# A change to a kernel

A Trainium2 kernel in raw Bass. Each change is traced through the code before it is run; then its result is given, and at the end why.

## The inputs

From the reference program:

~~~python
D_MODEL = 1024
BATCH = 1
SEQ = 128
DEPTH = 1
DEC_BATCH = 1
DEC_SEQ = 512
PAST_LEN = 128
GRID_W = 64
N_HEADS = 4
D_QK = 64
D_V = 128
ATTN_W = N_HEADS * D_V
CONV_W = D_MODEL - ATTN_W
CONV_K = 3
IN_W = 3 * ATTN_W + 3 * CONV_W
N_GROUPS = 4
EXP_PER_GROUP = 4
N_EXPERTS = N_GROUPS * EXP_PER_GROUP
TOP_K = 2
D_EXPERT = 512
ROPE_BASE = 10000.0
Q_BLOCK = 128
EPS = 1e-6
kernel_name = "hymba_diffattn_shortconv_hiermoe_dit_step"
_drawn_inputs = setup_inputs
def setup_inputs(seed: int = 0) -> dict:
    key = jax.random.key(seed)
    ks = jax.random.split(key, 26)
    def nrm(k, shape, s):
        return jax.random.normal(k, shape, jnp.float32) * s
    D = D_MODEL
    return {
        "x_prompt": nrm(ks[0], (BATCH, SEQ, D), 1.0),
        "x_sample": nrm(ks[1], (DEC_BATCH, DEC_SEQ, D), 1.0),
        "cache_k": nrm(ks[2], (DEC_BATCH, DEPTH, N_HEADS, PAST_LEN, 2 * D_QK), 1.0),
        "cache_v": nrm(ks[3], (DEC_BATCH, DEPTH, N_HEADS, PAST_LEN, D_V), 1.0),
        "c": nrm(ks[4], (DEC_BATCH, D), 1.0),
        "c_ctx": nrm(ks[5], (D,), 1.0),
        "w_mod": nrm(ks[6], (DEPTH, D, 6 * D), 0.5 * D ** -0.5),
        "b_mod": nrm(ks[7], (DEPTH, 6 * D), 0.02),
        "g_pre1": 1.0 + nrm(ks[8], (DEPTH, D), 0.02),
        "g_post1": 1.0 + nrm(ks[9], (DEPTH, D), 0.02),
        "g_pre2": 1.0 + nrm(ks[10], (DEPTH, D), 0.02),
        "g_post2": 1.0 + nrm(ks[11], (DEPTH, D), 0.02),
        "w_in": nrm(ks[12], (DEPTH, D, IN_W), D ** -0.5),
        "conv_w": nrm(ks[13], (DEPTH, CONV_K, CONV_W), CONV_K ** -0.5),
        "lambda_q1": nrm(ks[14], (DEPTH, D_QK), 0.1),
        "lambda_k1": nrm(ks[15], (DEPTH, D_QK), 0.1),
        "lambda_q2": nrm(ks[16], (DEPTH, D_QK), 0.1),
        "lambda_k2": nrm(ks[17], (DEPTH, D_QK), 0.1),
        "subln_g": 1.0 + nrm(ks[18], (DEPTH, D_V), 0.02),
        "w_o": nrm(ks[19], (DEPTH, D, D), D ** -0.5),
        "w_router_group": nrm(ks[20], (DEPTH, D, N_GROUPS), D ** -0.5),
        "w_router_expert": nrm(ks[21], (DEPTH, D, N_EXPERTS), D ** -0.5),
        "w_exp_gate": nrm(ks[22], (DEPTH, N_EXPERTS, D, D_EXPERT), D ** -0.5),
        "w_exp_up": nrm(ks[23], (DEPTH, N_EXPERTS, D, D_EXPERT), D ** -0.5),
        "w_exp_down": nrm(ks[24], (DEPTH, N_EXPERTS, D_EXPERT, D), D_EXPERT ** -0.5),
    }
def setup_inputs(seed=0):
    import zlib
    import numpy as np
    out = dict(_drawn_inputs(seed))
    spreads = {}
    factors = {'g_post2': 23.811, 'lambda_q1': 10.934}
    for name, (base, spread) in spreads.items():
        noise = np.random.default_rng([zlib.crc32(name.encode()), seed]).standard_normal(out[name].shape)
        drawn = base * np.exp(spread * noise) if base else spread * noise
        out[name] = __import__('jax').numpy.asarray(drawn.astype(out[name].dtype))
    for name, factor in factors.items():
        out[name] = (out[name] * factor).astype(out[name].dtype)
    return out
~~~

## The kernel

This version passes the check below. Parts that the changes do not touch are left out, as marked.

~~~python
import itertools
import math
from contextlib import ExitStack
import concourse.bass as bass
from concourse import mybir
F32 = mybir.dt.float32
F32R = mybir.dt.float32r
I32 = mybir.dt.int32
U32 = mybir.dt.uint32
ALU = mybir.AluOpType
ACT = mybir.ActivationFunctionType
AX = mybir.AxisListType.X
P = 128
# ... lines 14 to 16 left out
TB = (L_LAT + L_CTX) // P
# ... lines 18 to 29 left out
RAW, SPLIT = 4, 8
QUARTER = 2 * N
# ... lines 32 to 39 left out
def build(nc, a):
# ... lines 41 to 50 left out
    with ctx:
# ... lines 52 to 56 left out
        spl = sb("split_ring", [P, SPLIT, 2, QUARTER], F32R)
# ... lines 58 to 64 left out
        ident = sb("ident", [P, P])
# ... lines 66 to 73 left out
        ps = ctx.enter_context(nc.psum_tensor("ps", [P, 8, N], F32))
        psf = ps[:, :, :].rearrange("p b n -> p (b n)")
# ... lines 76 to 108 left out
        logit = sb("logits", [P, TB, GROUPS + NEXP])
# ... lines 110 to 113 left out
        S = {n: sem(n) for n in ("yg1 list_mm lists_in list_ready early_ready dn_last last_rows y_mm cv_hi cv_lo "
            "stage_in cond_in vec_tr rope_in ck_in cv_in wr_in "
            "hi lo cond_rows cond_tr cond_cols sel_ready zero_pads bmod_in hf_lat hf_ctx cat_hi cat_lo xT_lo aT_lo consts rms1 xn_ready "
# ... lines 117 to 121 left out
            "wo_mm wo_ev x2s rt2s rt3s h2s h2_tr h2T_ev lg_mm "
            "count_in first_oh first_half oh_ready cum_mm steer_ready zero_src zeroed h2_out list_col "
            "xs_in0 xs_in1 xs_tr xT_act g_mm u_mm sil act_a a_tr aT_ev dn_mm o_act os_out0 os_out1 "
            "ysq yrt yout y_dma dve_chain act_chain pool_chain").split()}
        def quarters(kind, c, lo=0, hi=4):
            return [(kind, c, r) for r in range(lo, hi)]
        def half(h):
            return quarters("mod", MOD_EARLY + h // 2, 2 * (h % 2), 2 * (h % 2) + 2)
# ... lines 130 to 132 left out
        SPLITS = {2: quarters("in", 1, 0, 1), 3: quarters("in", 1, 1, 3), 4: quarters("in", 1, 3, 4)}
        for i in range(4):
            SPLITS[5 + i] = quarters("in", 2, i, i + 1)
            SPLITS[10 + i] = quarters("conv", 0, i, i + 1)
        STEP_SPLITS = {}
        for u, item, lo, hi in ((0, ("conv", 1), 0, 2), (1, ("conv", 1), 2, 4), (2, ("conv", 2), 0, 2), (3, ("conv", 2), 2, 3),
# ... lines 139 to 141 left out
            STEP_SPLITS[u] = quarters(*item, lo, hi)
        ring = quarters("in", 0)
# ... lines 144 to 160 left out
        def weight(n, k, c, lo=0, hi=N):
            o = (k % 2) * N
            return spl[:, (4 * n + k // 2) % SPLIT, c, o + lo:o + hi]
        def conv_weight(n, k, c, part):
            o = (k % 2) * 3 * P + part * P
            return spl[:, (4 * n + k // 2) % SPLIT, c, o:o + P]
# ... lines 167 to 189 left out
        pt_ps = psf[:, 2048:2688]
# ... lines 191 to 211 left out
        h2T = [qkv[:, 6144:7168], qkv[:, 7168:8192]]
        def lin(tile, a, b):
            i, c = tile
            return a * c + b if i is None else i * (2 * a) + (a * c + b)
        def pos(tile, j, r):
            return 12 * tile[1] - 4 + 4 * j + r + (4 if tile[0] is None and tile[1] == 0 else 0)
        def moe_split_slot(tile, j, r):
            return (PRE_S + pos(tile, j, r)) % SPLIT
        def moe_raw(tile, j, r):
            n = pos(tile, j, r) % MOE_RAW
            if n < 4:
                return qkv[:, 2048 + 1024 * n:3072 + 1024 * n]
            if n < 8:
                return raw[:, n - 4, :]
            o = (0, 1024, 6144, 7168)[n - 8]
            return qkv[:, o:o + 1024]
        def moe_sem(tile, j, r):
            n = pos(tile, j, r) % MOE_RAW
            return rawl[n - 4] if 4 <= n < 8 else rawl[RAW + (n if n < 4 else n - 4)]
        def moe_lo(tile, j, r):
            n = PRE_S + pos(tile, j, r) + 1
            return n if tile[0] is None else tile[0] * 24 + n
        def moe_loaded(tile, j, r):
            n = pos(tile, j, r)
            v = (raw_count[n % MOE_RAW - 4] if 4 <= n % MOE_RAW < 8 else 0) + 16 * (n // MOE_RAW + 1)
            return v if tile[0] is None else tile[0] * 32 + v
# ... lines 238 to 254 left out
        LAST_BANKS = (0, 2, 6, 4, 0)
# ... lines 256 to 279 left out
        def _(sp):
# ... lines 281 to 341 left out
            def expert_quarters(tile, j, src, e):
                for r in range(4):
                    out = moe_raw(tile, j, r)
                    n = pos(tile, j, r)
                    if tile[0] is None and n < MOE_RAW:
                        if n == 4:
                            sp.wait_ge(S["h2s"], TB)
                        elif n == 10:
                            sp.wait_ge(S["lg_mm"], TB)
                    else:
                        v = PRE_S + n - MOE_RAW + 1
                        sp.wait_ge(S["lo"], v if tile[0] is None else tile[0] * 24 + v)
                    rows = slice(2 * r, 2 * r + 2)
                    if src is w_ed:
# ... lines 356 to 358 left out
                    sp.dma_start(out, src[e, :, rows, :].rearrange("a p k n -> p (a k) n")
                                 ).then_inc(moe_sem(tile, j, r), 16)
            def expert_of(tile):
                if tile[0] is None:
                    return slice(tile[1], tile[1] + 1)
                e = sp.value_load(steer[0:1, bass.ds(lin(tile, 1, 0), 1)], min_val=0, max_val=NEXP - 1)
# ... lines 365 to 389 left out
        def _(pool):
            pool.memset(ident[:, :], 0.0).then_inc(S["pool_chain"], 1)
# ... lines 392 to 399 left out
            pool.affine_select(out=ident[:, :], in_=ident[:, :], compare_op=ALU.not_equal, fill=1.0, base=0,
# ... lines 401 to 415 left out
            def stage_mod(c):
                brow, grow, _ = mod_mem(c)
# ... lines 418 to 447 left out
            def next_rows(tile):
                p = tile[1] % 2
                pool.wait_ge(S["xs_tr"], lin(tile, 1, -1))
                pool.wait_ge(S["list_col"], lin(tile, 2, -5))
                pool.tensor_tensor(rows_now[:, p:p + 1], lists[:, bass.ds(lin(tile, 1, 0), 1)], lists[:, 0:1], ALU.add).then_inc(S["list_col"], 1)
                pool.wait_ge(S["list_col"], lin(tile, 2, -4))
# ... lines 454 to 466 left out
            pool.wait_ge(S["xs_tr"], lin((rest, 2), 1, 1))
# ... lines 468 to 479 left out
        def _(act):
# ... lines 481 to 499 left out
            def split_hi(item):
# ... lines 501 to 511 left out
                nc.scalar.copy(spl[:, (4 * n + r) % SPLIT, 0, 0:m], raw[:, q % RAW, 0:m]).then_inc(S["hi"], 1)
# ... lines 513 to 518 left out
            def h_chunk(k):
# ... lines 520 to 527 left out
                nc.scalar.copy(hS[:, 0, k, :], hf_rows(k)).then_inc(S["hT_lat"], 1)
# ... lines 529 to 538 left out
            def mod_rows_out(c):
# ... lines 540 to 542 left out
                nc.scalar.copy(rows_late[c % 2], ps[:, mod_bank(c), :]).then_inc(S["mod_ev"], 1)
# ... lines 544 to 547 left out
            def k_out(g):
                act.wait_ge(S["qk_tr"], g + 1)
                b = g - TB + 1 if g < 2 * TB else 0
                nc.scalar.copy(kT[:, :, b * P:(b + 1) * P], ps[:, 4 + g % 2, :].rearrange("p (h t) -> p h t", h=H)).then_inc(S["qkT"], 1)
            def v_out(b):
                act.wait_ge(S["z_mm"], 2 * TB + b + 1)
                nc.scalar.copy(V[:, b + 1, :], ps[:, (2 * TB + b) % 2, :]).then_inc(S["v_done"], 1)
            split_hi(SPLITS[2][0])
            for g in range(3, 3 * TB):
# ... lines 557 to 563 left out
                elif g == 5:
                    q_out(2)
                    q_out(3)
                elif g == 6:
                    q_out(4)
                elif 7 <= g <= 12:
# ... lines 570 to 580 left out
            def exps(u):
                nk = keys_of(u)
                for c in range(2):
# ... lines 584 to 587 left out
                        act.wait_ge(S["p_ready"], u)
                    out = (p_mem[u % 2], e2_mem)[c]
                    nc.scalar.activation(out[:, 0:nk], psf[:, SC[c]:SC[c] + nk], ACT.Exp, bias=nm[:, u % 2, c:c + 1],
                                         accum_out=sm[:, u, c:c + 1]).then_inc(S[f"exp{c}"], 1)
            def pt_out(u):
                act.wait_ge(S["p_tr"], u + 1)
                if u >= 1:
                    act.wait_ge(S["pv_mm"], u)
                nk = keys_of(u)
                nc.scalar.copy(pt_mem[:, 0:nk], pt_ps[:, 0:nk]).then_inc(S["pt_act"], 1)
            def o_out(u):
                h, i = UNITS[u]
                act.wait_ge(S["pv_mm"], u + 1)
                if i >= 1 and h == 0:
                    act.wait_ge(S["o_tr"], i)
                nc.scalar.activation(catT[:, BLOCKS[i], h, :], o_ps, ACT.Square, accum_out=oss[:, u:u + 1])
                nc.scalar.copy(o_rows[:, h, :], o_ps).then_inc(S["o_evac"], 1)
            def o_root(i):
                act.wait_ge(S["o_var"], i + 1)
                nc.scalar.activation(rto, vv, ACT.Sqrt).then_inc(S["o_root"], 1)
            def heads_out(i):
                act.wait_ge(S["o_tr"], i + 1)
                b = BLOCKS[i]
                nc.scalar.activation(h2[:, b, 0:N], pt_ps[:, 0:N], ACT.Identity, scale=subg).then_inc(S["o_cat"], 1)
            def conv_out(g):
                cb = g // 3
                act.wait_ge(S["conv_mm"], g + 1)
                if g == 0:
                    act.wait_ge(S["qk_tr"], 2 * TB + 1)
                else:
                    act.wait_ge(S["conv_y"], 2 * cb)
                nc.scalar.copy(Cst[:, 0:LOW], ps[:, CONV_BANK, 0:LOW])
                nc.scalar.copy(Cst[:, LOW:TOK], ps[:, CONV_BANK + 1, 0:HIGH]).then_inc(S["conv_c"], 1)
            def cat_hi(i):
                act.wait_ge(S["o_cat"], i + 1)
                act.wait_ge(S["conv_mm"], 12)
                b = BLOCKS[i]
                nc.scalar.copy(hs[:, 0, b * D:b * D + N], h2[:, b, 0:N]).then_inc(S["cat_hi"], 1)
            def conv_hi(i):
                act.wait_ge(S["conv_y"], 8)
                b = BLOCKS[i]
                nc.scalar.copy(hs[:, 0, b * D + N:(b + 1) * D], h2[:, b, N:D]).then_inc(S["cv_hi"], 1)
            def mixer_square(i):
                b = BLOCKS[i]
                banks = WO_BANK[i] * N
                act.wait_ge(S["wo_mm"], i + 1)
                link(nc.scalar.activation(h2[:, b, :], psf[:, banks:banks + D], ACT.Square, accum_out=ss2[:, b:b + 1]))
                if i < 2:
                    nc.scalar.copy(h2[:, b, :], psf[:, banks:banks + D]).then_inc(S["wo_ev"], 1)
            def mixer_root(i):
                b = BLOCKS[i]
                nc.scalar.activation(rt2[:, b:b + 1], ss2[:, b:b + 1], ACT.Sqrt, bias=epsc, scale=1.0 / D).then_inc(S["rt2s"], 1)
            def x2_square(i):
                b = BLOCKS[i]
                act.wait_ge(S["x2s"], i + 1)
                link(nc.scalar.activation(h2[:, b, :], x[:, b, :], ACT.Square, accum_out=ss3[:, b:b + 1]))
                nc.scalar.activation(rt3[:, b:b + 1], ss3[:, b:b + 1], ACT.Sqrt, bias=epsc, scale=1.0 / D).then_inc(S["rt3s"], 1)
            def h2T_out(i):
                act.wait_ge(S["h2_tr"], i + 1)
# ... lines 647 to 654 stand in the diff
                    conv_out(u)
                if u == 14:
                    mixer_square(0)
                elif u == 17:
                    mixer_square(1)
                for item in STEP_SPLITS.get(u, ()):
                    split_hi(item)
                pt_out(u)
                if u < LAST:
                    exps(u + 1)
                if u == 14:
                    mixer_root(0)
                elif u == 17:
                    mixer_root(1)
                elif u == 15:
                    x2_square(0)
                elif u == 18:
                    x2_square(1)
                if u == 11:
                    cat_hi(0)
                    conv_hi(0)
                    cat_hi(1)
                elif u == 12:
                    conv_hi(1)
                    conv_hi(2)
                elif u == 13:
                    conv_hi(3)
                elif u == 14:
                    conv_hi(4)
                o_out(u)
                if u % H == 0 and u > 0:
                    heads_out(u // H - 1)
                if u == 13:
                    cat_hi(2)
                elif u == 16:
                    cat_hi(3)
                if u % H == H - 1:
                    o_root(u // H)
            heads_out(TB - 1)
            cat_hi(TB - 1)
            mixer_square(2)
            mixer_root(2)
            x2_square(2)
            h2T_out(0)
            h2T_out(1)
            mixer_square(3)
            mixer_root(3)
            h2T_out(2)
# ... lines 703 to 722 stand in the diff
            split_expert((None, 0), 1)
            def xT_hi(tile):
                for b in range(2):
                    if tile[0] is None and tile[1] == 0 and b == 0:
                        act.wait_ge(S["first_half"], 1)
                    else:
                        act.wait_ge(S["xs_tr"], lin(tile, 1, 1))
                    nc.scalar.copy(hs[:, 0, b * N:(b + 1) * N], ps[:, 2 + b, :]).then_inc(S["xT_act"], 1)
            def aT_hi(tile):
                act.wait_ge(S["a_tr"], lin(tile, 1, 1))
                nc.scalar.copy(hs[:, 0, 1024:1536], ps[:, 4, :]).then_inc(S["aT_ev"], 1)
            def out_rows(tile):
                p = tile[1] % 2
                act.wait_ge(S["dn_mm"], lin(tile, 4, 4))
                i, c = tile
                act.wait_ge(S[f"os_out{p}"], 16 * (c // 2) + 16 if i is None else 16 * i + (16 * (c // 2) + 16))
                nc.scalar.copy(ostage[p], psf[:, 2560:3584]).then_inc(S["o_act"], 1)
                act.wait_ge(S["o_act"], lin(tile, 1, 1))
                at = lin(tile, P, 0)
                dst = os_d[at:at + P, :] if i is None else os_d[bass.ds(at, P), :]
                act.dma_start(dst, ostage[p]).then_inc(S[f"os_out{p}"], 16)
            def gate_act(tile):
                act.wait_ge(S["g_mm"], lin(tile, 4, 4))
                if tile[0] is not None or tile[1] > 0:
                    act.wait_ge(S["act_a"], lin(tile, 1, 0))
                nc.scalar.activation(sil, ps[:, 0, :], ACT.Silu).then_inc(S["sil"], 1)
            def expert_tile(tile):
                if tile[0] is not None:
                    split_expert(tile, 0)
                aT_hi((tile[0], tile[1] - 1))
                if tile[0] is not None:
                    out_rows((tile[0], tile[1] - 2))
                split_expert(tile, 1)
                gate_act(tile)
                split_expert(tile, 2)
                xT_hi((tile[0], tile[1] + 1))
            act.wait_ge(S["steer_ready"], 1)
            xT_hi((None, 0))
            split_expert((None, 1), 0)
            act.wait_ge(S["steer_ready"], 1)
            gate_act((None, 0))
            xT_hi((None, 1))
            expert_tile((None, 1))
            later = act.value_load(steer[0:1, 30:31], min_val=NEXP // 2 - 1, max_val=MAX_PAIRS - 1)
            with act.Fori(0, later) as i:
                expert_tile((i, 2))
                expert_tile((i, 3))
            split_expert((later, 2), 0)
            aT_hi((later, 1))
            out_rows((later, 0))
            def gated_row(b):
                act.wait_ge(gathered[b], 32)
                nc.scalar.activation(yg(b, 1), yg(b, 1), ACT.Identity, scale=gate[:, 1, b:b + 1]).then_inc(S["yg1"], 1)
            def row_square(b):
                y = psf[:, LAST_BANKS[b] * N:LAST_BANKS[b] * N + D]
                act.wait_ge(S["y_mm"], b + 1)
                link(nc.scalar.activation(yg(b, 1), y, ACT.Square, accum_out=ss4[:, b:b + 1]))
                nc.scalar.activation(rt4[:, b:b + 1], ss4[:, b:b + 1], ACT.Sqrt, bias=epsc, scale=1.0 / D).then_inc(S["yrt"], 1)
            for b in range(TB):
# ... lines 782 to 789 left out
        def _(dve):
# ... lines 791 to 797 left out
            nc.vector.reduce_sum(sel[:, :], ident[:, :].rearrange("p (j m) -> p m j", j=4)[:, 0:2, :], axis=AX).then_inc(S["sel_ready"], 1)
# ... lines 799 to 810 left out
            def split_lo(item):
# ... lines 812 to 815 left out
                dve.wait_ge(S["hi"], 4 * n + r + 1)
                tt(spl[:, slot, 1, 0:m], raw[:, rslot, 0:m], spl[:, slot, 0, 0:m].bitcast(F32), ALU.subtract).then_inc(S["lo"], 1)
# ... lines 818 to 916 left out
            for g in range(3, 3 * TB):
# ... lines 918 to 920 left out
                elif g == 4:
                    rope_rows(2)
                    rope_rows(3)
                elif g <= 2 * TB:
# ... lines 925 to 936 left out
            def maxes(u):
                nk = keys_of(u)
                for c in range(2):
                    dve.wait_ge(S["s_mm"], 2 * u + c + 1)
                    nc.vector.reduce_max(nm[:, u % 2, c:c + 1], psf[:, SC[c]:SC[c] + nk], axis=AX, negate=True).then_inc(S["neg_max"], 1)
# ... lines 942 to 985 left out
            def mixer_add(i):
                b = BLOCKS[i]
                c = 1 if b == CTX else 0
                banks = WO_BANK[i] * N
                rows = h2[:, b, :] if i < 2 else psf[:, banks:banks + D]
                dve.wait_ge(S["gate1_in"], 32)
                dve.wait_ge(x_again[b], 16)
                dve.wait_ge(S["rt2s"], i + 1)
                link(nc.vector.reciprocal(rs2[:, b:b + 1], rt2[:, b:b + 1]))
                link(stt(h2[:, b, :], rows, rs2[:, b:b + 1], gate1[:, c, :], ALU.mult, ALU.mult))
                tt(x[:, b, :], x[:, b, :], h2[:, b, :], ALU.add).then_inc(S["x2s"], 1)
            def second_norm(i):
                b = BLOCKS[i]
                c = 1 if b == CTX else 0
                dve.wait_ge(S["scale2_in"], 32)
                dve.wait_ge(S["shift2_in"], 32)
                dve.wait_ge(S["rt3s"], i + 1)
                link(nc.vector.reciprocal(rs3[:, b:b + 1], rt3[:, b:b + 1]))
                link(stt(h2[:, b, :], x[:, b, :], rs3[:, b:b + 1], scale2[:, c, :], ALU.mult, ALU.mult))
                tt(h2[:, b, :], h2[:, b, :], shift2[:, c, :], ALU.add).then_inc(S["h2s"], 1)
            maxes(0)
            combine(0)
            for u in range(LAST + 1):
                splits = STEP_SPLITS.get(u, ())
                if u < 12 and u % 3 == 1:
                    conv_gate(u // 3)
                elif u < 12 and u % 3 == 2:
                    conv_out(u // 3)
                if u < LAST:
                    maxes(u + 1)
                for item in splits[0:1]:
                    split_lo(item)
                if u < LAST:
                    combine(u + 1)
                if u < 12 and u % 3 == 1:
                    conv_taps(u // 3)
                if u == 11:
                    cat_lo(0)
                    conv_lo(0)
                    cat_lo(1)
                elif u == 12:
                    conv_lo(1)
                    conv_lo(2)
                elif u == 13:
                    conv_lo(3)
                    cat_lo(2)
                elif u == 14:
                    conv_lo(4)
                for item in splits[1:]:
                    split_lo(item)
                if u == 14:
                    mixer_add(0)
                elif u == 15:
                    second_norm(0)
                elif u == 16:
                    cat_lo(3)
                elif u == 17:
                    mixer_add(1)
                elif u == 18:
                    second_norm(1)
                if u % H == H - 1:
# ... lines 1047 to 1061 stand in the diff
            dve.wait_ge(S["consts"], 9)
            link(ts(rw["io8"], iota[:, 0:16], -1.0, 16.0, ALU.mult, ALU.add))
            link(ts(rw["e128"], iota[:, 0:16], float(P), None, ALU.mult))
            link(ts(rw["c15"], rw["e128"], -1.0, float((NEXP - 1) * P), ALU.mult, ALU.add))
            link(nc.vector.memset(rw["A"][:, 80:96], 0.0))
            dve.wait_ge(S["lg_mm"], TB)
            link(nc.vector.tensor_copy(logit[:, :, :], ps[:, 5, 0:TB * 20].rearrange("p (b n) -> p b n", b=TB)))
            def ranked(n):
                return rw["io8"][:, 0:n].rearrange("p (o n) -> p o n", o=1).broadcast_to([P, TB, n])
            def first_max(out, vals, m, n):
                link(nc.vector.reduce_max(m, vals, axis=AX))
                link(tt(out, vals, bcast(m, n), ALU.is_equal))
                link(tt(out, out, ranked(n), ALU.mult))
                link(nc.vector.reduce_max(rw["f"], out, axis=AX))
                link(tt(out, out, bcast(rw["f"], n), ALU.is_equal))
            link(nc.vector.reduce_max(rw["gm"], G, axis=AX))
            link(tt(v3("dg"), G, bcast(rw["gm"], GROUPS), ALU.subtract))
            link(stt(v3("oh"), v3("dg"), 0.0, ranked(GROUPS), ALU.is_equal, ALU.mult))
            link(nc.vector.reduce_max(rw["f"], v3("oh"), axis=AX))
            link(tt(v3("oh"), v3("oh"), bcast(rw["f"], GROUPS), ALU.is_equal))
            oh4 = rw["oh"].rearrange("p (b g o) -> p b g o", b=TB, o=1).broadcast_to([P, TB, GROUPS, EPG])
            v4 = lambda ap: ap.rearrange("p b (g e) -> p b g e", g=GROUPS)
            link(ts(v4(v3("t80")), oh4, -1.0, BIG, ALU.add, ALU.mult))
            link(tt(v3("E"), E16, v3("t80"), ALU.add))
            first_max(v3("o1"), v3("E"), rw["m1"], NEXP)
            link(stt(v3("E"), v3("o1"), -4 * BIG, v3("E"), ALU.mult, ALU.add))
            first_max(v3("o2"), v3("E"), rw["m2"], NEXP)
            tt(rw["A"][:, 0:80], rw["o1"], rw["o2"], ALU.add).then_inc(S["oh_ready"], 1)
            tt(rw["d2"], rw["m2"], rw["m1"], ALU.subtract).then_inc(S["oh_ready"], 1)
            dve.wait_ge(S["exp0"], len(UNITS) + 2)
            link(nc.vector.reduce_sum(rw["sg"], v3("eg"), axis=AX))
            link(nc.vector.reciprocal(rw["ps"], rw["sg"]))
            link(ts(rw["m1"], rw["e2"], 1.0, None, ALU.add))
            link(nc.vector.reciprocal(rw["m2"], rw["m1"]))
            link(tt(gate[:, 0, :], rw["m2"], rw["ps"], ALU.mult))
            link(tt(gate[:, 1, :], gate[:, 0, :], rw["e2"], ALU.mult))
            dve.wait_ge(S["cum_mm"], 1)
            link(nc.vector.tensor_copy(v3("R"), ps[:, 4, 0:TB * 16].rearrange("p (b n) -> p b n", b=TB)))
            dve.wait_ge(S["count_in"], 1)
            link(stt(rw["v"], v3("R")[:, :, 0], 1.0, rw["A"][:, 0:80].rearrange("p (b n) -> p b n", b=TB)[:, :, 0], ALU.add, ALU.mult))
            for b in range(TB):
                ins = ts(oneh[:, b, :], count, rw["v"][:, b:b + 1], None, ALU.is_equal)
            ins.then_inc(S["first_oh"], 1)
            cntp = ps[:, 4, 80:96]
            link(ts(rw["nt"], cntp, float(P), None, ALU.is_gt))
            for j in range(2, 5):
                link(stt(rw["nt"], cntp, float(P * j), rw["nt"], ALU.is_gt, ALU.add))
            link(nc.vector.tensor_tensor_scan(rw["st"], ones[:, 0:16], rw["nt"], 0.0, ALU.mult, ALU.add))
            link(tt(rw["b2"], rw["st"], rw["nt"], ALU.subtract))
            link(stt(rw["b2"], rw["b2"], float(P), rw["c15"], ALU.mult, ALU.add))
            every = lambda name: rw[name].rearrange("p (o n) -> p o n", o=1).broadcast_to([P, TB, 16])
            rw["slot"] = rw["E"]
            link(tt(v3("slot"), v3("R"), every("e128"), ALU.add))
            link(stt(v3("t80"), v3("R"), float(P), every("b2"), ALU.is_ge, ALU.mult))
            link(tt(v3("slot"), v3("slot"), v3("t80"), ALU.add))
            dve.wait_ge(S["h2s"], TB)
            for j, o in enumerate(("o1", "o2")):
                link(tt(v3("t80"), v3(o), v3("slot"), ALU.mult))
                link(nc.vector.reduce_sum(rw["sl"][:, j * TB:(j + 1) * TB], v3("t80"), axis=AX))
            cmp = rw["cmp"][0:1, :].rearrange("p (t e) -> p t e", t=10)
# ... lines 1122 to 1135 left out
            def xT_lo(tile, halves=range(2)):
                for b in halves:
                    dve.wait_ge(S["xT_act"], lin(tile, 2, b + 1))
                    tt(hs[:, 1, b * N:(b + 1) * N], ps[:, 2 + b, :], hs[:, 0, b * N:(b + 1) * N].bitcast(F32),
                       ALU.subtract).then_inc(S["xT_lo"], 1)
            def aT_lo(tile):
                dve.wait_ge(S["aT_ev"], lin(tile, 1, 1))
                tt(hs[:, 1, 1024:1536], ps[:, 4, :], hs[:, 0, 1024:1536].bitcast(F32), ALU.subtract).then_inc(S["aT_lo"], 1)
            def gated(tile):
                dve.wait_ge(S["sil"], lin(tile, 1, 1))
                dve.wait_ge(S["u_mm"], lin(tile, 4, 4))
                if tile[0] is not None or tile[1] > 0:
                    dve.wait_ge(S["a_tr"], lin(tile, 1, 0))
                tt(act_rows, ps[:, 1, :], sil, ALU.mult).then_inc(S["act_a"], 1)
            def expert_tile(tile):
                if tile[0] is not None:
                    split_lo_moe(tile, 0)
                aT_lo((tile[0], tile[1] - 1))
                split_lo_moe(tile, 1)
                split_lo_moe(tile, 2)
# ... lines 1156 to 1178 left out
            split_lo_moe((None, 0), 1, (0, 1))
# ... lines 1180 to 1186 left out
            split_lo_moe((None, 0), 1, (2, 3))
            split_lo_moe((None, 1), 0)
# ... lines 1189 to 1204 left out
            split_lo_moe((later, 2), 0)
# ... lines 1206 to 1215 left out
            def row_out(b):
                c = 1 if b == CTX else 0
                y = psf[:, LAST_BANKS[b] * N:LAST_BANKS[b] * N + D]
# ... lines 1219 to 1231 left out
        def _(pe):
            mm = nc.tensor.matmul
# ... lines 1234 to 1237 left out
            def mod_early(n):
                if n >= 2:
                    pe.wait_ge(S["a1_ready"], 1)
                for k in range(KC):
# ... lines 1242 to 1247 left out
                    ins = mm(ps[g:g + 32, 4 + n % 2, :], condz[:, k, :], early_slot(j)[:, (k % 2) * N:(k % 2 + 1) * N],
# ... lines 1249 to 1251 left out
            def mod_cols(n):
                pe.wait_ge(S["mod_ev"], n + 1)
                for j in range(4):
                    ins = mm(ps[:, 4 + n % 2, 2 * j:2 * j + 2], rows_early[n % 2][:, j * P:(j + 1) * P], sel[:, :], start=True, stop=True)
                ins.then_inc(S["col_mm"], 1)
            def mod_half(h):
                c, s = MOD_EARLY + h // 2, h % 2
                if s == 0:
                    if c == MOD_EARLY:
                        pe.wait_ge(S["hf_ctx"], KC)
                    elif c == MOD_EARLY + 1:
                        pe.wait_ge(S["roped"], 1)
                    elif c >= MOD_EARLY + 2:
                        pe.wait_ge(S["mod_row"], c - MOD_EARLY - 1)
                for j in range(4):
# ... lines 1267 to 1270 left out
                    ins = mm(ps[32 * j:32 * j + 32, mod_bank(c), :], condz[:, k, :], raw[:, q % RAW, (k % 2) * N:(k % 2 + 1) * N],
# ... lines 1272 to 1274 left out
            def mod_sums(c):
                pe.wait_ge(S["mod_ev"], c + 1)
                mm(ps[0:2, mod_bank(c), :], sel[:, :], rows_late[c % 2], start=True, stop=True).then_inc(S["mod_sum"], 1)
            def ctx_transposes(f):
# ... lines 1279 to 1282 left out
                for j in range(4):
                    k = 4 * f + j
                    ins = nc.tensor.transpose(ps[:, 2, j * P:(j + 1) * P], x[:, CTX, k * P:(k + 1) * P], ident[:, :])
                ins.then_inc(S["h_trc"], 1)
            def h_transposes(k):
                if k >= 2:
                    pe.wait_ge(S["hf_lat"], k - 1)
                for b in range(4):
                    ins = nc.tensor.transpose(ps[:, k % 2, b * P:(b + 1) * P], x[:, b, k * P:(k + 1) * P], ident[:, :])
                ins.then_inc(S["h_tr"], 1)
            def z_first(k):
# ... lines 1294 to 1296 left out
                for g, bank in enumerate((3, 6, 7)):
                    for s, m in PASSES:
                        ins = mm(ps[:, bank, :], hS[:, s, k, g * P:(g + 1) * P], weight(n, k, m),
# ... lines 1300 to 1304 left out
            nc.tensor.transpose(ps[:, 7, 0:2 * KC], crow, ident[0:2 * KC, 0:2 * KC]).then_inc(S["cond_tr"], 1)
            pe.wait_ge(S["stage_in"], 16 * 7)
            nc.tensor.transpose(ps[:, 6, 0:23], vrow, ident[0:23, 0:23]).then_inc(S["vec_tr"], 1)
# ... lines 1308 to 1315 left out
            mm(ps[:, 6, 0:1], ones[0:DQ, :], lamp[0:DQ, :], start=True, stop=True)
            mm(ps[:, 3, 0:1], ones[DQ:P, :], lamp[DQ:P, :], start=True, stop=True).then_inc(S["lam_mm"], 1)
# ... lines 1318 to 1338 left out
            def transpose_rows(g):
# ... lines 1340 to 1342 left out
                for h in range(H):
                    ins = nc.tensor.transpose(ps[:, 4 + g % 2, h * P:(h + 1) * P], qr(g)[:, h * P:(h + 1) * P], ident[:, :])
                ins.then_inc(S["qk_tr"], 1)
            def transpose_cached():
                pe.wait_ge(S["ck_in"], 16)
                pe.wait_ge(S["qkT"], 2 * TB - 1)
                for h in range(H):
                    ins = nc.tensor.transpose(ps[:, 4, h * P:(h + 1) * P], ck[:, h, :], ident[:, :])
                ins.then_inc(S["qk_tr"], 1)
            def z_rows(g, halves):
# ... lines 1353 to 1356 left out
                elif g >= 2 * TB + 2:
                    pe.wait_ge(S["v_done"], g - 2 * TB - 1)
                for k in range(KC):
# ... lines 1360 to 1362 left out
                    for s, m in PASSES:
                        ins = mm(ps[:, g % 2, :], hS[:, s, k, b * P:(b + 1) * P], weight(n, k, m),
                                 start=(k == 0 and s + m == 0), stop=(k == KC - 1 and s == 1))
                ins.then_inc(S["z_mm"], 1)
            for g in range(3, 3 * TB):
# ... lines 1368 to 1376 left out
                elif g == 4:
                    transpose_rows(2)
                    transpose_rows(3)
                elif g <= 2 * TB:
                    transpose_rows(g - 1)
                elif g == 2 * TB + 1:
# ... lines 1383 to 1386 left out
            def conv_chunk(g, k):
# ... lines 1388 to 1391 left out
                elif k == 0:
                    pe.wait_ge(*((S["conv_y"], 2 * cb), (S["conv_c"], cb + 1), (S["conv_u"], 2 * cb + 2))[j])
                part_ready(n, k)
                for s, m in PASSES:
                    w = conv_weight(n, k, s, part)
                    ends = dict(start=(k == 0 and s + m == 0), stop=(k == KC - 1 and s == 1))
                    mm(ps[:, CONV_BANK, 0:LOW], w, hS[:, m, k, 0:LOW], **ends)
                    ins = mm(ps[:, CONV_BANK + 1, 0:HIGH], w, hS[:, m, k, LOW:TOK], **ends)
                if k == KC - 1:
                    ins.then_inc(S["conv_mm"], 1)
            def wo_chunk(i, j, k):
# ... lines 1403 to 1410 left out
                for kk in (k, k + 1):
                    for s, m in PASSES:
                        ins = mm(ps[:, banks + j, :], cS[:, s, b, kk, :], weight(place["o", j], kk, m),
                                 start=(kk == 0 and s + m == 0), stop=(kk == KC - 1 and s == 1))
                if j == 1 and k == KC - 2:
                    ins.then_inc(S["wo_mm"], 1)
            def scores(u):
# ... lines 1418 to 1426 left out
                if b < CTX:
                    mm(psf[:, 0:512], qa, ka[:, 0:512], start=True, stop=True)
                    mm(psf[:, 1024:1536], qb, kb[:, 0:512], start=True, stop=True)
                    mm(psf[:, 512:640], qa, ka[:, 512:640], start=True, stop=True).then_inc(S["s_mm"], 1)
                    mm(psf[:, 1536:1664], qb, kb[:, 512:640], start=True, stop=True).then_inc(S["s_mm"], 1)
                else:
                    mm(psf[:, 0:P], qa, ka[:, KEYS:KEYS + P], start=True, stop=True).then_inc(S["s_mm"], 1)
                    mm(psf[:, 1024:1024 + P], qb, kb[:, KEYS:KEYS + P], start=True, stop=True).then_inc(S["s_mm"], 1)
            def p_transposes(u):
# ... lines 1436 to 1441 left out
                for j in range(keys_of(u) // P):
                    ins = nc.tensor.transpose(pt_ps[:, j * P:(j + 1) * P], p_mem[u % 2][:, j * P:(j + 1) * P], ident[:, :])
                ins.then_inc(S["p_tr"], 1)
            def pv(u):
# ... lines 1446 to 1448 left out
                for j in range(nb):
                    kb = j if BLOCKS[i] < CTX else 5
                    ins = mm(o_ps, pt_mem[:, j * P:(j + 1) * P], V[:, kb, h * P:(h + 1) * P], start=(j == 0), stop=(j == nb - 1))
                ins.then_inc(S["pv_mm"], 1)
            def o_transposes(i):
                pe.wait_ge(S["o_norm"], i + 1)
                pe.wait_ge(S["pt_act"], min(H * (i + 1), LAST) + 1)
                for h in range(H):
                    ins = nc.tensor.transpose(pt_ps[:, h * P:(h + 1) * P], o_rows[:, h, :], ident[:, :])
                ins.then_inc(S["o_tr"], 1)
            conv, wo = iter(CONV), iter(WO)
            def conv_next(n):
                for g, k in itertools.islice(conv, n):
                    conv_chunk(g, k)
            def wo_next(n):
                for i, j, k in itertools.islice(wo, n):
                    wo_chunk(i, j, k)
            conv_next(3)
            scores(0)
            conv_next(5)
            for u in range(LAST + 1):
                if u < LAST:
                    scores(u + 1)
                p_transposes(u)
                if u < 11:
                    conv_next(3)
                elif u >= 12:
                    wo_next(1)
                pv(u)
                if u % H == 0 and u > 0:
                    o_transposes(u // H - 1)
                if u < 11:
                    conv_next(5)
                elif u == 11:
                    wo_next(3)
                else:
                    wo_next(1 if u in (13, 16, 19) else 2)
            def row_transposes(i):
                b = BLOCKS[i]
                pe.wait_ge(S["h2s"], i + 1)
                if i >= 1:
                    pe.wait_ge(S["h2T_ev"], i)
                for k in range(KC):
                    ins = nc.tensor.transpose(psf[:, 3072 + k * P:3072 + (k + 1) * P], h2[:, b, k * P:(k + 1) * P], ident[:, :])
                ins.then_inc(S["h2_tr"], 1)
            def logits(i):
                b = BLOCKS[i]
                pe.wait_ge(S["h2T_ev"], i + 1)
                for k in range(KC):
                    ins = mm(ps[:, 5, b * 20:(b + 1) * 20], h2T[i % 2][:, k * P:(k + 1) * P], wr[:, k, :], start=(k == 0), stop=(k == KC - 1))
                ins.then_inc(S["lg_mm"], 1)
            wo_next(2)
            o_transposes(TB - 1)
            wo_next(6)
            pe.wait_ge(S["wr_in"], 32)
            pe.wait_ge(S["o_cat"], TB)
            pe.wait_ge(S["x2s"], 3)
            row_transposes(0)
            wo_next(2)
            logits(0)
            row_transposes(1)
            wo_next(2)
            logits(1)
# ... lines 1512 to 1525 stand in the diff
                ins = mm(ps[:, 4, 16 * j:96], ones[:, :], rw["A"][:, 0:96 - 16 * j], start=False, stop=(j == TB))
            ins.then_inc(S["cum_mm"], 1)
            def x_transposes(tile):
                p = tile[1] % 2
                i, c = tile
                n = 16 * ((c + 1) // 2)
                pe.wait_ge(S[f"xs_in{p}"], n if i is None else 16 * i + n)
                for k in range(KC):
                    ins = nc.tensor.transpose(ps[:, 2 + k // 4, (k % 4) * P:(k % 4 + 1) * P], xtile[p][:, k * P:(k + 1) * P], ident[:, :])
                ins.then_inc(S["xs_tr"], 1)
            def token_lists():
                pe.wait_ge(S["lists_in"], 1)
                for m in range(2 * TB):
                    ins = mm(list_ps, list_oh[:, m, :], list_val[:, m, :], start=(m == 0), stop=(m == 2 * TB - 1))
                ins.then_inc(S["list_mm"], 1)
            def gate_up(tile):
                for j in range(2):
                    for k in range(KC):
                        if j == 0 and k % 4 == 0:
                            pe.wait_ge(S["xT_lo"], lin(tile, 2, k // 4 + 1))
                        if k % 2 == 0:
                            pe.wait_ge(S["lo"], moe_lo(tile, j, k // 2))
                        slot = moe_split_slot(tile, j, k // 2)
                        for s, m in PASSES:
                            ins = mm(ps[:, j, :], xS[:, s, k, :], spl[:, slot, m, (k % 2) * N:(k % 2 + 1) * N],
                                     start=(k == 0 and s + m == 0), stop=(k == KC - 1 and s == 1))
                        if k % 2:
                            ins.then_inc(S[("g_mm", "u_mm")[j]], 1)
                        if tile[0] is None and tile[1] == 0 and j == 0 and k == 3:
                            token_lists()
            def a_transposes(tile):
                pe.wait_ge(S["act_a"], lin(tile, 1, 1))
                for k in range(4):
                    ins = nc.tensor.transpose(ps[:, 4, k * P:(k + 1) * P], act_rows[:, k * P:(k + 1) * P], ident[:, :])
                ins.then_inc(S["a_tr"], 1)
            def down(tile, turn, j):
                pe.wait_ge(S["aT_lo"], lin(tile, 1, 1))
                if tile[0] is not None or tile[1] > 0:
                    pe.wait_ge(S["o_act"], lin(tile, 1, 0))
                for k in range(4):
                    pe.wait_ge(S["lo"], moe_lo(turn, j, k))
                    for half in range(2):
                        for s, m in PASSES:
                            ins = mm(ps[:, 5 + half, :], aS[:, s, k, :], spl[:, moe_split_slot(turn, j, k), m, half * N:(half + 1) * N],
                                     start=(k == 0 and s + m == 0), stop=(k == 3 and s == 1))
                    ins.then_inc(S["dn_mm"], 1)
            def last_down(tile, turn):
                pe.wait_ge(S["aT_lo"], lin(tile, 1, 1))
                pe.wait_ge(S["o_act"], lin(tile, 1, 0))
                for half in range(2):
                    for k in range(4):
                        pe.wait_ge(S["lo"], moe_lo(turn, 0, k))
                        for s, m in PASSES:
                            ins = mm(ps[:, 5 + half, :], aS[:, s, k, :], spl[:, moe_split_slot(turn, 0, k), m, half * N:(half + 1) * N],
                                     start=(k == 0 and s + m == 0), stop=(k == 3 and s == 1))
                    ins.then_inc(S["dn_last"], 1)
            def last_add(b, half):
                bank = LAST_BANKS[b] + half
                mm(ps[:, bank, :], last_g[:, b * P:(b + 1) * P], last_out[:, half * N:(half + 1) * N], start=True, stop=False)
            def row_add(b):
                pe.wait_ge(S["ysq"], b + 1)
                for half in range(2):
                    ins = mm(ps[:, LAST_BANKS[b] + half, :], ident[:, :], yg(b, 0)[:, half * N:(half + 1) * N], start=False, stop=True)
# ... lines 1589 to 1594 left out
            keep_busy(4)
            pe.wait_ge(S["h2s"], TB)
            pe.wait_ge(S["first_oh"], 1)
            for k in range(KC):
                for b in range(TB):
                    ins = mm(ps[:, 2 + k // 4, (k % 4) * P:(k % 4 + 1) * P], h2[:, b, k * P:(k + 1) * P], oneh[:, b, :],
# ... lines 1601 to 1613 left out
            keep_busy(12)
            last_down((later, 1), (later, 2))
            pe.wait_ge(S["xT_lo"], lin((later, 2), 2, 2))
# ... lines 1617 to 1644 left out
def kernel(**inputs):
# ... lines 1646 to 1660 left out
    return tuple(r.results[0][name] for name, _ in _OUTS)
~~~

## The check

Each version is built for the chip and then run in the instruction-level simulator with its race detector on. The run must end, and the outputs must be finite and agree with the reference within bounds. A version can fail by a data race, a semaphore race, a deadlock, NaN or inf, wrong values, a read of memory that it has not written, or a refusal by the build. The simulator fills memory that was never written with NaN and refuses most reads of bytes that still belong to an earlier tile.

## Change 1, to the kernel above

~~~diff
--- before.py
+++ after.py
@@ -647,8 +647,18 @@
                 if i >= 2:
                     act.wait_ge(S["lg_mm"], i - 1)
                 b = BLOCKS[i]
+                nc.scalar.copy(h2T[i % 2], psf[:, 3072:4096]).then_inc(S["h2T_ev"], 1)
                 act.dma_start(h2_d[b * P:(b + 1) * P, :], h2[:, b, :]).then_inc(S["h2_out"], 16)
-                nc.scalar.copy(h2T[i % 2], psf[:, 3072:4096]).then_inc(S["h2T_ev"], 1)
+            def split_expert(tile, j, quarters=range(4)):
+                for r in quarters:
+                    if tile[0] is None and tile[1] == 0:
+                        act.wait_ge(S["wo_mm"], TB)
+                    elif tile[0] is None and j < 2:
+                        act.wait_ge(S[("g_mm", "u_mm")[j]], r + 1)
+                    else:
+                        act.wait_ge(S[("u_mm", "dn_mm", "g_mm")[j]], lin(tile, 4, (-3, -7, 1)[j] + r))
+                    act.wait_ge(moe_sem(tile, j, r), moe_loaded(tile, j, r))
+                    nc.scalar.copy(spl[:, moe_split_slot(tile, j, r), 0, :], moe_raw(tile, j, r)).then_inc(S["hi"], 1)
             exps(0)
             for u in range(LAST + 1):
                 if u < 12 and u % 3 == 0:
@@ -703,20 +713,11 @@
             x2_square(3)
             mixer_square(4)
             mixer_root(4)
+            split_expert((None, 0), 0, (0,))
             h2T_out(3)
             x2_square(4)
+            split_expert((None, 0), 0, (1, 2, 3))
             h2T_out(4)
-            def split_expert(tile, j):
-                for r in range(4):
-                    if tile[0] is None and tile[1] == 0:
-                        act.wait_ge(S["wo_mm"], TB)
-                    elif tile[0] is None and j < 2:
-                        act.wait_ge(S[("g_mm", "u_mm")[j]], r + 1)
-                    else:
-                        act.wait_ge(S[("u_mm", "dn_mm", "g_mm")[j]], lin(tile, 4, (-3, -7, 1)[j] + r))
-                    act.wait_ge(moe_sem(tile, j, r), moe_loaded(tile, j, r))
-                    nc.scalar.copy(spl[:, moe_split_slot(tile, j, r), 0, :], moe_raw(tile, j, r)).then_inc(S["hi"], 1)
-            split_expert((None, 0), 0)
             act.wait_ge(S["oh_ready"], 2)
             nc.scalar.activation(rw["eg"], rw["dg"], ACT.Exp).then_inc(S["exp0"], 1)
             nc.scalar.activation(rw["e2"], rw["d2"], ACT.Exp).then_inc(S["exp0"], 1)
@@ -1047,15 +1048,17 @@
                     block_var(u // H)
                     block_norm(u // H)
             cat_lo(TB - 1)
-            for i in range(2, TB):
-                mixer_add(i)
-                second_norm(i)
             def split_lo_moe(tile, j, quarters=range(4)):
                 for r in quarters:
                     dve.wait_ge(S["hi"], moe_lo(tile, j, r))
                     slot = moe_split_slot(tile, j, r)
                     tt(spl[:, slot, 1, :], moe_raw(tile, j, r), spl[:, slot, 0, :].bitcast(F32), ALU.subtract).then_inc(S["lo"], 1)
-            split_lo_moe((None, 0), 0)
+            for i in range(2, TB):
+                mixer_add(i)
+                if i == TB - 1:
+                    split_lo_moe((None, 0), 0, (0,))
+                second_norm(i)
+            split_lo_moe((None, 0), 0, (1, 2, 3))
             v3 = lambda name, b=TB: rw[name].rearrange("p (b n) -> p b n", b=b)
             bcast = lambda ap, n: ap.rearrange("p (b o) -> p b o", o=1).broadcast_to([P, TB, n])
             G, E16 = logit[:, :, 0:GROUPS], logit[:, :, GROUPS:]
@@ -1512,14 +1515,17 @@
             row_transposes(2)
             wo_next(4)
             logits(2)
-            row_transposes(3)
-            logits(3)
-            row_transposes(4)
-            logits(4)
             def keep_busy(n):
                 for _ in range(n):
-                    mm(ps[:, 7, 0:P], ident[:, :], ident[:, :], start=True, stop=True)
-            keep_busy(14)
+                    mm(ps[:, 4, 0:P], ident[:, :], ident[:, :], start=True, stop=True)
+            row_transposes(3)
+            keep_busy(5)
+            logits(3)
+            keep_busy(11)
+            row_transposes(4)
+            keep_busy(5)
+            logits(4)
+            keep_busy(22)
             pe.wait_ge(S["oh_ready"], 1)
             mm(ps[:, 4, 0:96], tri[:, :], rw["A"], start=True, stop=False)
             for j in range(1, TB + 1):
~~~

### Trace

1. The diff, hunk by hunk.
 - ACT `h2T_out`: the copy of `psf[:, 3072:4096]` (banks 6 and 7) into `h2T`, with `h2T_ev`, now precedes the DMA of `h2` to `h2_d`. `split_expert` moves up and gains `quarters`.
 - ACT tail: quarter 0 of expert (None, 0), j 0 is split before `h2T_out(3)`, and quarters 1 to 3 between `x2_square(4)` and `h2T_out(4)`. It touches `spl`, `hi`, `wo_mm` and the load semaphores.
 - DVE: `split_lo_moe` moves up. Quarter 0 goes between `mixer_add(4)` and `second_norm(4)`, the rest after. It touches `spl` and `lo`.
 - PE: `keep_busy` writes `ps[:, 4, 0:P]` instead of `ps[:, 7, 0:P]`. It is defined earlier, and is called with 5, 11, 5 and 22 around `row_transposes(3)`, `logits(3)`, `row_transposes(4)` and `logits(4)`.

2. `h2T_out`. Can the later DMA read `h2` too late or too early? `act.wait_ge(S["h2_tr"], i + 1)` implies that PE passed `pe.wait_ge(S["h2s"], i + 1)`, so the rows of block b are final. The printed lines that follow name these rows of `h2` only to read them (the gather matmuls). The copy and the DMA touch different destinations. Who waits on `h2_out` is left out, but its count is unchanged. This closes.

3. Quarter order on `hi` and `lo`. For tile (None, 0), j 0, `pos` is -4 + 0 + r + 4 = r, so `moe_lo` is PRE_S + r + 1 for r = 0, 1, 2, 3. ACT still issues 0, 1, 2, 3 and then j 1; DVE does likewise. The work placed between them (`h2T_out`, `x2_square`, `second_norm`) increments neither semaphore. The counts agree.

4. Are the slots free earlier? `split_expert` waits for `S["wo_mm"], TB`, which `mixer_square(4)` already waited for on the same engine. All wo matmuls have then completed, and they are the last printed readers of the split ring before the experts. The raw inputs are `qkv[:, 2048 + 1024 * n ...]` for n = 0 to 3; `h2T` is `qkv[:, 6144:8192]`, which is disjoint. The load of each quarter is waited for by `moe_sem`. In `expert_quarters`, n = 0 to 3 meets no `h2s` or `lg_mm` wait; those stand at n = 4 and n = 10. SP's earlier lines are left out.

5. Does the interleave make a cycle?
 - ACT: `mixer_root(4)` (`rt2s` = 5), split q0, `h2T_out(3)`, `x2_square(4)`, splits 1 to 3, `h2T_out(4)`.
 - DVE: `second_norm(3)` (`h2s` = 4), `mixer_add(4)` needing `rt2s` 5, lo q0 needing hi q0, `second_norm(4)` needing `rt3s` 5, then lo 1 to 3.
 - PE: `row_transposes(3)` needs `h2s` 4 and `h2T_ev` 3; `logits(3)` needs `h2T_ev` 4; `row_transposes(4)` needs `h2s` 5.
 ACT's `h2T_out(3)` needs `h2_tr` 4 and `lg_mm` 2, both reachable from `h2s` 4. `x2_square(4)` needs `x2s` 5 from `mixer_add(4)`, which precedes lo q0. Each wait points backwards, so there is no cycle in the printed lines.

6. The four calls of `keep_busy` before the cumulative count. Is bank 4 idle there? `pt_ps = psf[:, 2048:2688]` covers bank 4 and 128 columns of bank 5. The last `pt_ps` reader is `heads_out(TB - 1)`, and PE waits for `S["o_cat"], TB` before `row_transposes(0)`. The row transposes use banks 6 and 7 and the logits use bank 5. `WO_BANK` is left out, so bank 4 cannot be fully cleared of wo output. The wo counts put 24 chunks up to the end of the unit loop, three blocks. The wait for `x2s` 3 ahead of `row_transposes(0)` suggests that block 2 also sat in banks 6 and 7. The remaining two blocks fit in banks 0 to 3. Nothing printed conflicts here, and moving off bank 7 is needed, because ACT reads banks 6 and 7 after `row_transposes(3)`.

7. The count after them: `mm(ps[:, 4, 0:96], tri[:, :], rw["A"], start=True, stop=False)`, on the same queue after `keep_busy(22)`. By the Trainium skill's PSUM page, `first_mm` clears the bits and overwrites, and matmuls complete in program order, so the junk in columns 0 to 95 is replaced. The last matmul then increments `cum_mm`.

8. Other calls of the same function. The body change also governs two calls that the diff does not show: `keep_busy(4)`, just before `pe.wait_ge(S["h2s"], TB)` and `pe.wait_ge(S["first_oh"], 1)`, and `keep_busy(12)`, just before `last_down`. What does bank 4 hold at those times?

9. At `keep_busy(4)`. Bank 4 holds the counts. DVE runs `dve.wait_ge(S["cum_mm"], 1)`, then `tensor_copy(v3("R"), ps[:, 4, 0:TB * 16]...)`, then a wait for `count_in`, the `v` op, five `oneh` ops and the `first_oh` increment. Only after that does it read `cntp = ps[:, 4, 80:96]`, in the `nt` op with `ALU.is_gt` and three more `stt` ops. PE, after `ins.then_inc(S["cum_mm"], 1)`, meets only function definitions in the printed lines, then `keep_busy(4)`: four start matmuls onto `ps[:, 4, 0:128]`, which contains columns 0 to 95. No printed PE wait stands between `cum_mm` and that write. Lines 1589 to 1594 are left out. A hidden wait would have to cover the `cntp` reads, which come after `first_oh`, and would make the next printed wait for `first_oh` pointless. The `first_oh` wait is placed after the filler, so it orders nothing here.

10. Consequence. PE's write of bank 4 and DVE's reads of its columns 0:80 and 80:96 are unordered. By the Trainium skill's PSUM page, a TensorE write and a VectorE read in one bank and quadrant at once raise a collision. The data would be wrong too: identity products would replace the counts, so `nt`, `st` and the steering would be corrupted. The unordered access comes first.

11. At `keep_busy(12)`. `a_transposes` writes `ps[:, 4, :]`, which `aT_hi` on ACT and `aT_lo` on DVE read for tile (later, 1). The wait `S["aT_lo"], lin(tile, 1, 1)` is inside `last_down`, after the filler. Lines 1601 to 1613 are left out, so where that tile's transposes stand is not shown. The same hazard is likely there, but step 9 does not need it.

12. Weighing. The splits, the `h2T_out` swap and the new filler calls close on printed waits, apart from `WO_BANK`. The shared body of `keep_busy` now overwrites bank 4 at a call between `cum_mm` and `first_oh`, while DVE still has to read that bank. The forecast is a data race on PSUM bank 4, with wrong counts as the effect behind it. The residual doubt is the six unseen lines before `keep_busy(4)`.

Verdict before the run: it fails with a data race (chance of passing: 6 in 100).

### Result

The version failed with a data race.

~~~text
PsumBankConflict: PSUM bank conflict (core 0): DVE READ(ps) and the earlier PE WRITE(ps) both use PSUM bank 4, partitions 0-31, and nothing orders them: the earlier instruction is PE instruction #1777 and engine DVE is only synchronized with PE instructions through #1773.
Prior Instruction I-5159 :  PE Matmult out=[dt.float32@ps_set+2048:[[4096, 128], [1, 128]]] in=[dt.float32@ident_set:[[128, 128], [1, 128]], dt.float32@ident_set:[[128, 128], [1, 128]]] start_tensor_calc=True stop_tensor_calc=True tile_size=(128, 128) tile_position=(0, 0) 
Current Instruction I-2549 : DVE TensorCopy wait:S[cum_mm]>=1 out=[dt.float32@work_set+1560:[[2048, 128], [1, 80]]] in=[dt.float32@ps_set+2048:[[4096, 128], [1, 80]]]  update:S[dve_chain]++1
~~~

## Trying a fix

Step 9 found this: PE #1777 is the last `keep_busy(4)` matmul; DVE's `R` copy is synchronized through #1773, the `cum_mm` increment. Bank 4 should serve only the four new calls; a default of bank 7 also protects `keep_busy(12)` of step 11.

~~~diff
--- before.py
+++ after.py
@@ -1516,15 +1516,15 @@
             wo_next(4)
             logits(2)
-            def keep_busy(n):
+            def keep_busy(n, bank=7):
                 for _ in range(n):
-                    mm(ps[:, 4, 0:P], ident[:, :], ident[:, :], start=True, stop=True)
+                    mm(ps[:, bank, 0:P], ident[:, :], ident[:, :], start=True, stop=True)
             row_transposes(3)
-            keep_busy(5)
+            keep_busy(5, 4)
             logits(3)
-            keep_busy(11)
+            keep_busy(11, 4)
             row_transposes(4)
-            keep_busy(5)
+            keep_busy(5, 4)
             logits(4)
-            keep_busy(22)
+            keep_busy(22, 4)
             pe.wait_ge(S["oh_ready"], 1)
             mm(ps[:, 4, 0:96], tri[:, :], rw["A"], start=True, stop=False)
~~~

The later fillers return to bank 7, as in the passing version, so no PE filler write follows `cum_mm` onto the counts. The four new calls stay on bank 4, whose printed readers finished before `S["o_cat"], TB`; the count matmul then overwrites it in queue order. The remaining risk is a left-out use of bank 4, such as `WO_BANK`, or a fault in the earlier splits that the first one hid. The semaphore counts are unchanged, so a pass is likely. Chance of passing: 90 in 100.

The patched version passed the check.

The run confirms that the splits, the copy order and four filler calls on bank 4 pass together; it tests no hunk alone, and the patched version was not run on a chip. The patch cures the fault: the later write leaves bank 4, and no order is added. It gives up only bank 4 at `keep_busy(4)` and `keep_busy(12)`. The message names no call, but #1777 is an identity matmul onto bank 4, four instructions after #1773. At the calls after `cum_mm` the patch changes only the bank, and the gather matmuls put `keep_busy(12)` far later, so the call is `keep_busy(4)`.

## Why change 1 failed

The Trainium skill's PSUM page decides it: a TensorE write and a VectorE read at once in one bank and quadrant raise an error. Before the change `keep_busy(4)` wrote bank 7, whose last `h2T_ev` reader `logits(4)` had waited for. A chip could be harmed, depending on timing (not run): the identity products could also replace the counts before DVE reads them.

The trace in hindsight. Step 9 decided it. Steps 3, 5 and 7 hold as well: `pos` equals r, and the waits for `h2T_out(3)` are at 4 and 2. Step 6 rested partly on a guess about `WO_BANK`; the passing run with bank 4 kept in all four calls before the count settles it for the check. The doubt about the lines before `keep_busy(4)` is settled too: the message shows no ordering there. The second fault that step 11 held likely, at `keep_busy(12)`, was never reported, and the lines that would decide it are left out; the patched version cannot have it on bank 4, because that call writes bank 7 again.

To carry over. When a change edits the body of a shared helper so that it uses another PSUM bank, list every call, unedited ones included. At each call, check what that bank holds and whether every access to it by another engine is ordered against the helper's.
